# Index-score matmuls batched by head pair, with odd heads' split halves swapped, across the tensor, scalar and vector streams

A Trainium2 kernel in raw Bass, reviewed for correctness before it was run.

## The reference

~~~python
import jax, jax.numpy as jnp
from jax import lax
import numpy as np
D_MODEL = 1024
BATCH = 1
SEQ = 2048
DEPTH = 1
C_CONV = 512
CONV_WIDTH = 31
N_HEADS = 8
HEAD_DIM = 64
H_IDX = 8
D_IDX = 64
TOPK_MAX = 256
Q_BLOCK = 128
D_FF = 2816
N_BRANCH = 2
RMS_EPS = 1e-6
LN_EPS = 1e-5
IN_SIZES = (2 * C_CONV, N_HEADS * HEAD_DIM, HEAD_DIM, HEAD_DIM, H_IDX * D_IDX, D_IDX, H_IDX, N_BRANCH * D_MODEL)
N_IN = 2 * C_CONV + N_HEADS * HEAD_DIM + 2 * HEAD_DIM + H_IDX * D_IDX + D_IDX + H_IDX + N_BRANCH * D_MODEL
kernel_name = "hybrid_conformer_conv_dsa_gated_block"
def _rmsnorm(x, g):
    x32 = x.astype(jnp.float32)
    y = x32 * lax.rsqrt(jnp.mean(x32 * x32, axis=-1, keepdims=True) + RMS_EPS)
    return (y * g.astype(jnp.float32)).astype(x.dtype)
def _layernorm(x, g, b):
    x32 = x.astype(jnp.float32)
    mu = jnp.mean(x32, axis=-1, keepdims=True)
    xc = x32 - mu
    y = xc * lax.rsqrt(jnp.mean(xc * xc, axis=-1, keepdims=True) + LN_EPS)
    return (y * g.astype(jnp.float32) + b.astype(jnp.float32)).astype(x.dtype)
def _alibi_slopes(n):
    return jnp.exp2(-8.0 * jnp.arange(1, n + 1, dtype=jnp.float32) / n)
def _split_cols(u):
    parts, off = [], 0
    for sz in IN_SIZES:
        parts.append(u[..., off:off + sz])
        off += sz
    return parts
def _conv_module(u, conv_w, conv_b, ln_g, ln_b, w_pw_out):
    a, gt = u[..., :C_CONV], u[..., C_CONV:]
    h = a * jax.nn.sigmoid(gt)
    h = lax.conv_general_dilated(
        h, conv_w[:, None, :].astype(h.dtype), window_strides=(1,),
        padding=[(CONV_WIDTH - 1, 0)],
        dimension_numbers=('NWC', 'WIO', 'NWC'), feature_group_count=C_CONV) + conv_b
    h = jax.nn.silu(_layernorm(h, ln_g, ln_b))
    return h @ w_pw_out
def _dsa_attention(q, k, v, q_idx, k_idx, w_idx, slopes):
    B, L = q.shape[0], q.shape[1]
    topk = min(TOPK_MAX, L // 4)
    nb = L // Q_BLOCK
    def to_blocks(a):
        return jnp.moveaxis(a.reshape((B, nb, Q_BLOCK) + a.shape[2:]), 1, 0)
    s_pos = jnp.arange(L)
    gather = jax.vmap(lambda table, ii: table[ii])
    def block(xs):
        start, qb, qib, wb = xs
        t = start + jnp.arange(Q_BLOCK)
        causal = s_pos[None, :] <= t[:, None]
        rel = jax.nn.relu(jnp.einsum('bqhd,bsd->bqhs', qib, k_idx))
        score = jnp.einsum('bqh,bqhs->bqs', wb, rel).astype(jnp.float32)
        score = jnp.where(causal[None], score, -jnp.inf)
        _, idx = lax.top_k(score, topk)
        k_sel = gather(k, idx)
        v_sel = gather(v, idx)
        att = jnp.einsum('bqhd,bqkd->bhqk', qb, k_sel).astype(jnp.float32) * (HEAD_DIM ** -0.5)
        dist = (t[None, :, None] - idx).astype(jnp.float32)
        att = att - slopes[None, :, None, None] * dist[:, None]
        valid = (idx <= t[None, :, None])[:, None]
        att = jnp.where(valid, att, -jnp.inf)
        p = jax.nn.softmax(att, axis=-1).astype(v.dtype)
        return jnp.einsum('bhqk,bqkd->bqhd', p, v_sel)
    starts = jnp.arange(nb, dtype=jnp.int32) * Q_BLOCK
    out = lax.map(block, (starts, to_blocks(q), to_blocks(q_idx), to_blocks(w_idx)))
    return jnp.moveaxis(out, 0, 1).reshape(B, L, N_HEADS * HEAD_DIM)
def setup_inputs(seed: int = 0) -> dict:
    key = jax.random.key(seed)
    ks = jax.random.split(key, 20)
    f32 = jnp.float32
    def nrm(k, shape, fan_in):
        return jax.random.normal(k, shape, f32) * (fan_in ** -0.5)
    def gain(k, shape):
        return 1.0 + 0.02 * jax.random.normal(k, shape, f32)
    return {
        "x": jax.random.normal(ks[0], (BATCH, SEQ, D_MODEL), f32),
        "norm_mix": gain(ks[1], (DEPTH, D_MODEL)),
        "w_in": nrm(ks[2], (DEPTH, D_MODEL, N_IN), D_MODEL),
        "b_gate": 0.02 * jax.random.normal(ks[3], (DEPTH, N_BRANCH * D_MODEL), f32),
        "conv_w": nrm(ks[4], (DEPTH, CONV_WIDTH, C_CONV), CONV_WIDTH),
        "conv_b": 0.02 * jax.random.normal(ks[5], (DEPTH, C_CONV), f32),
        "conv_ln_g": gain(ks[6], (DEPTH, C_CONV)),
        "conv_ln_b": 0.02 * jax.random.normal(ks[7], (DEPTH, C_CONV), f32),
        "w_conv_out": nrm(ks[8], (DEPTH, C_CONV, D_MODEL), C_CONV),
        "w_attn_out": nrm(ks[9], (DEPTH, N_HEADS * HEAD_DIM, D_MODEL), N_HEADS * HEAD_DIM),
        "w_out": nrm(ks[10], (DEPTH, D_MODEL, D_MODEL), D_MODEL),
        "norm_ffn": gain(ks[11], (DEPTH, D_MODEL)),
        "w_ffn_gate": nrm(ks[12], (DEPTH, D_MODEL, D_FF), D_MODEL),
        "w_ffn_up": nrm(ks[13], (DEPTH, D_MODEL, D_FF), D_MODEL),
        "w_ffn_down": nrm(ks[14], (DEPTH, D_FF, D_MODEL), D_FF),
        "norm_final": gain(ks[15], (D_MODEL,)),
    }
def reference(x, norm_mix, w_in, b_gate, conv_w, conv_b, conv_ln_g, conv_ln_b,
              w_conv_out, w_attn_out, w_out, norm_ffn, w_ffn_gate, w_ffn_up,
              w_ffn_down, norm_final):
    B, L, _ = x.shape
    slopes = _alibi_slopes(N_HEADS)
    for layer in range(DEPTH):
        h = _rmsnorm(x, norm_mix[layer])
        u = h @ w_in[layer]
        u_conv, u_q, u_k, u_v, u_qi, u_ki, u_wi, u_g = _split_cols(u)
        y_conv = _conv_module(u_conv, conv_w[layer], conv_b[layer], conv_ln_g[layer],
                              conv_ln_b[layer], w_conv_out[layer])
        q = u_q.reshape(B, L, N_HEADS, HEAD_DIM)
        q_idx = u_qi.reshape(B, L, H_IDX, D_IDX) * (D_IDX ** -0.5)
        w_idx = u_wi * (H_IDX ** -0.5)
        y_attn = _dsa_attention(q, u_k, u_v, q_idx, u_ki, w_idx, slopes) @ w_attn_out[layer]
        g = jax.nn.sigmoid(u_g + b_gate[layer])
        merged = g[..., :D_MODEL] * y_conv + g[..., D_MODEL:] * y_attn
        x = x + merged @ w_out[layer]
        hf = _rmsnorm(x, norm_ffn[layer])
        x = x + (jax.nn.silu(hf @ w_ffn_gate[layer]) * (hf @ w_ffn_up[layer])) @ w_ffn_down[layer]
    return _rmsnorm(x, norm_final)
_drawn_inputs = setup_inputs
def setup_inputs(seed=0):
    import zlib
    import numpy as np
    out = dict(_drawn_inputs(seed))
    spreads = {}
    factors = {'b_gate': 8.0,
     'conv_b': 4.221,
     'conv_ln_g': 6.853,
     'conv_ln_b': 8.0,
     'norm_ffn': 4.074,
     'norm_final': 2.862}
    for name, (base, spread) in spreads.items():
        noise = np.random.default_rng([zlib.crc32(name.encode()), seed]).standard_normal(out[name].shape)
        drawn = base * np.exp(spread * noise) if base else spread * noise
        out[name] = __import__('jax').numpy.asarray(drawn.astype(out[name].dtype))
    for name, factor in factors.items():
        out[name] = (out[name] * factor).astype(out[name].dtype)
    return out
~~~

## The kernel before

This version passed the check below.

Parts that the change does not touch are left out, as marked.

~~~python
import concourse.bass as bass
from concourse import mybir
from concourse.bass import ds
from contextlib import ExitStack
def build_block(nc, A):
    f32, f32r = mybir.dt.float32, mybir.dt.float32r
    i32 = mybir.dt.int32
    ALU, ACT, AX = mybir.AluOpType, mybir.ActivationFunctionType, mybir.AxisListType
    P = 128
    SEQ, D = A["x"].shape[1], A["x"].shape[2]
    CC = A["conv_b"].shape[1]
    TAPS = A["conv_w"].shape[1]
    DFF = A["w_ffn_gate"].shape[2]
    HEADS, DH, TOPK = 8, 64, 256
    RMS_EPS, LN_EPS = 1e-6, 1e-5
    ROWS = 512
    GROUPS = SEQ // ROWS
    RT = ROWS // P
    KD = D // P
    KC = CC // P
    NF = DFF // P
    PARTS = [8, 8, 6]
    assert sum(PARTS) == NF
    SIDE = 7
# ... lines 25 to 28 left out
    MASKED = -3.0e37
    BIG = 1.0e30
    COL_A, COL_GT = 0, CC
    COL_Q = 2 * CC
    COL_KV = COL_Q + HEADS * DH
    COL_QI = COL_KV + 2 * DH
    COL_KIWI = COL_QI + HEADS * DH
    COL_GA = COL_KIWI + DH + HEADS
    COL_GB = COL_GA + D
    N_CONV, N_Q, N_GATE, N_CO = 2 * KC, 2 * HEADS * DH // P, KD, KC
    A_CONV, A_Q = 0, N_CONV
    A_KV = A_Q + N_Q
    A_KIWI = A_KV + 1
    A_GB = A_KIWI + 1
    A_GA = A_GB + N_GATE
    A_CO = A_GA + N_GATE
    KEYS_FIRST = [A_KIWI, *range(A_Q + 4, A_Q + 8), *range(N_CONV), *range(A_Q, A_Q + 4), *range(A_KV, A_KV + 1),
                  *range(A_GB, A_CO + N_CO)]
    LEN = {"A": A_CO + N_CO, "C": HEADS * DH // P + KD, "F": 3 * NF}
    ORDER = [("A", 0), ("C", 0)]
# ... lines 49 to 51 left out
    BASE, TOTAL = {}, 0
# ... lines 53 to 56 left out
    PLACE = {"A": 0, "C": LEN["A"], "F": LEN["A"] + LEN["C"]}
    KEPT = sum(LEN.values())
    PHASE_OF = [ph for ph in ORDER for _ in range(LEN[ph[0]])]
    FRESH = [g == 0 for _, g in PHASE_OF]
    NTH_FRESH = [sum(FRESH[:c]) for c in range(TOTAL)]
    SLOT = [(c - BASE[PHASE_OF[c]]) % (2 if FRESH[c] else 3) for c in range(TOTAL)]
    LANDING = [sum(not FRESH[b] and SLOT[b] == SLOT[c] for b in range(c)) for c in range(TOTAL)]
# ... lines 64 to 77 left out
    def kv_hi_at(g, j):
        if g > 0:
            return (2 * N_Q + 4) * g + 2 * N_Q + 2 * j + 2
        return 2 if j else 2 * N_Q + 4
    def idx_bank(g, n):
        if g == 0:
            return (2 + n) % 4
        return (6, 7, 2, 3, 0, 1)[n % 6] if n < six_banks(g) else (2, 3, 0, 1)[n % 4]
    def idx_held(g, n):
        return max((m for m in range(n) if idx_bank(g, m) == idx_bank(g, n)), default=-1)
    WOVEN = (0, 3, 3, 4)
    def six_banks(g):
        second = next(n for n in range(IDX_UNITS[g]) if 2 * 3 * KD in woven_steps(g, n))
        return second - 3
    def woven_bank(g, q):
        return pair_bank(g - 1, 0, q // 2) + q % 2
    def woven_steps(g, n):
        total, early, late, skip = WOVEN[g] * 3 * KD, 6, 10, 4
        def upto(m):
            if m <= skip:
                return 0
            if m == IDX_UNITS[g]:
                return total
# ... lines 101 to 113 left out
    def side_steps(n):
# ... lines 115 to 118 left out
        return range(KC) if n == first else range(min(at, SIDE * KC), min(at + 2, SIDE * KC))
    def q_bank(g, j):
        return (j + 1) % 4 if g == 0 and j >= 4 else j % 4
    def blocks(g):
        return range(RT * g, RT * g + RT)
    def picks(b):
        return (b + 1) * P > TOPK
    def units(b):
        n = (b + 1) * P
        return [(s, min(512, n - s)) for s in range(0, n, 512)]
    IDX_UNITS = [sum(HEADS * len(units(b)) for b in blocks(g) if picks(b)) for g in range(GROUPS)]
    BITS = 31
    SPLIT = RT // 2
    COUNT_DVE, COUNT_ACT = SEQ - TOPK, SEQ
    PICKED = [sum(picks(b) for b in blocks(g)) for g in range(GROUPS)]
    x_v = A["x"][0].rearrange("(t p) d -> p t d", p=P)
    out_v = A["out"][0].rearrange("(t p) d -> p t d", p=P)
    win_v = A["w_in"][0].rearrange("(k p) n -> p k n", p=P)
    wco_v = A["w_conv_out"][0].rearrange("(k p) n -> p k n", p=P)
    wao_v = A["w_attn_out"][0].rearrange("(k p) n -> p k n", p=P)
# ... lines 139 to 142 left out
    gb_dram = nc.dram_tensor("gate_b_scratch", (GROUPS, P, KD, ROWS), f32, kind="Internal").ap()
    ma_dram = nc.dram_tensor("conv_branch_scratch", (GROUPS, P, KD, ROWS), f32, kind="Internal").ap()
    x1_dram = nc.dram_tensor("x1_scratch", (GROUPS, P, RT, D), f32, kind="Internal").ap()
    kept_dram = nc.dram_tensor("split_weights_scratch", (KEPT, P, 2, 1024), f32, kind="Internal").ap()
    qs_dram = nc.dram_tensor("q_scratch", (GROUPS, P, HEADS, ROWS), f32, kind="Internal").ap()
    ctx = ExitStack()
    with ctx:
        def sb(name, shape, dt):
            return ctx.enter_context(nc.sbuf_tensor(name, shape, dt))
        def region(first, second):
            with nc.sbuf_tensor(*first) as a:
                pass
            return a, sb(*second)
        def sem(name):
            return ctx.enter_context(nc.semaphore(name))
        attn, HT = region(("attn", [P, 2 * KD * ROWS], f32), ("HT", [P, 2, KD, ROWS], f32r))
        GAIN = attn[:, 6 * ROWS:8 * ROWS]
        NY = attn[:, KD * ROWS:2 * KD * ROWS].rearrange("p (t d) -> p t d", t=RT)
# ... lines 161 to 167 left out
        XR, QS = region(("XR", [P, RT, D], f32), ("QS", [P, HEADS, ROWS], f32r))
        YS, QI = region(("YS", [P, RT, D], f32), ("QI", [P, HEADS, ROWS], f32r))
        DIAG = YS[:, 0, 0:2 * P].rearrange("p (t n) -> p t n", t=2)
        M = QI[:, :, :].rearrange("p (m a) n -> p m (a n)", m=2)
        ATS = QI[:, :, :].rearrange("p (m a) n -> p m a n", m=2)
        KH = sb("KH", [P, SEQ], f32r)
        KL = sb("KL", [P, SEQ], f32r)
        IH = sb("IH", [P, SEQ], f32r)
        IL = sb("IL", [P, SEQ], f32r)
        VV = sb("VV", [P, SEQ // P, 2, DH], f32r)
        WS = sb("WS", [P, 2, 2, 1024], f32r)
        RAW, W3 = region(("RAW", [P, 2, 1024], f32), ("W3", [P, 2, 1024], f32r))
        TMP, PT = region(("TMP", [P, 4, 512], f32), ("PT", [P, 2, 2, 512], f32r))
        W_SIZE = KC * (ROWS + TAPS - 1) + KC * ROWS + KD * ROWS
        W, WR = region(("W", [P, W_SIZE], f32), ("WR", [P, W_SIZE], f32r))
        XA = W[:, 0:RT * D].rearrange("p (t d) -> p t d", t=RT)
        VECTORS = (RT + 2) * D
        GW = ROWS + TAPS - 1
        GLU = W[:, 0:KC * GW].rearrange("p (c n) -> p c n", c=KC)
        ACC = W[:, KC * GW:KC * GW + KC * ROWS].rearrange("p (c n) -> p c n", c=KC)
        PAIRSUM = [GLU[:, c, 0:ROWS] for c in range(KC)]
        SWISH = [WR[:, at:at + KC * ROWS].rearrange("p (c n) -> p c n", c=KC) for at in (0, KC * GW)]
        SGA = W[:, KC * GW + KC * ROWS:].rearrange("p (c n) -> p c n", c=KD)
        XF = W[:, KC * GW + KC * ROWS:].rearrange("p (t d) -> p t d", t=RT)
        SC = W[:, 0:RT * SEQ].rearrange("p (t n) -> p t n", t=RT)
        SC0 = probs[:, 0:RT * 2 * ROWS].rearrange("p (t n) -> p t n", t=RT)[:, :, ROWS:2 * ROWS]
        GB = W[:, 0:KD * ROWS].rearrange("p (c n) -> p c n", c=KD)
        MA = W[:, KD * ROWS:2 * KD * ROWS].rearrange("p (c n) -> p c n", c=KD)
        HIST = sb("HIST", [P, KC, TAPS - 1], f32)
# ... lines 197 to 218 left out
        PS = ctx.enter_context(nc.psum_tensor("PS", [P, 8, 512], f32))
        TAPSUM = PS[:, 4:8, :]
        SIDE_PROD = probs[:, 2 * RT * ROWS:2 * RT * ROWS + 2 * ROWS].rearrange("p (s n) -> p s n", s=2)
        V_MIX, V_FFN, V_BG, V_CB, V_LG, V_LB = 0, 8, 16, 32, 36, 40
# ... lines 223 to 282 left out
        PAIRS = RT * HEADS // 2
# ... lines 284 to 290 left out
        PT_BASE = [sum(len(slots(a)[0]) for a in range(g)) for g in range(GROUPS)]
        def parts_of(g):
            return (g + 2) // 2
        PART_BASE = [sum(2 * PAIRS * parts_of(a) for a in range(g)) for g in range(GROUPS)]
# ... lines 295 to 304 left out
        EXP_BASE = [sum((4 if halved(a) else 2) * PAIRS for a in range(g)) for g in range(GROUPS)]
        WHOLE = sum(PAIRS for a in range(GROUPS) if not halved(a))
# ... lines 307 to 319 left out
        MASK_BASE = [sum((RT - 1) * (a + 1) for a in range(g)) for g in range(GROUPS + 1)]
# ... lines 321 to 647 left out
        def _(act):
            def hi(c, slot):
# ... lines 650 to 653 left out
                if n >= 2:
                    act.wait_ge(w_used, before(c, slot) + 1)
                    act.wait_ge(w_kept[slot], 16 * (n // 2))
                nc.scalar.activation(WS[:, slot, 0, :], RAW[:, slot, :], ACT.Copy).then_inc(w_hi, 1)
            def used(c):
                act.wait_ge(w_used, c + 1)
# ... lines 660 to 676 left out
            def root_table():
                act.wait_ge(eps_ready, 1)
                nc.scalar.activation(den[:, 0, 0:1], eps[:, :], ACT.Sqrt)
            def scale_third(first, src, dst):
                act.wait_ge(factors_ready, first + 1)
                nc.scalar.activation(dst[:, 2, :], src[:, 2, :], ACT.Copy, scale=ssq[:, 2, 2:3]).then_inc(third_scaled, 1)
            def roots(n, pair):
                act.wait_ge(ssq_done, RT * n + 2 * pair + 2)
                nc.scalar.activation(ssq[:, 2, 2 * pair:2 * pair + 2], ssq[:, 0, 2 * pair:2 * pair + 2], ACT.Sqrt, scale=1.0 / D,
                                     bias=eps[:, :]).then_inc(root_done, 1)
            def scale_rows(n, src, dst):
                act.wait_ge(sqrt_done, 2 * n - 1)
                nc.scalar.activation(ssq[:, 2, 0:4], ssq[:, 1, 0:4], ACT.Sqrt).then_inc(sqrt_done, 1)
                act.wait_ge(rstd_done, n)
                for t in range(RT):
                    nc.scalar.activation(dst[:, t, :], src[:, t, :], ACT.Copy, scale=ssq[:, 2, t:t + 1]).then_inc(xn_ready, 1)
            def transposed_hi(n, dst, vec, ks, bank0):
                for i, k in enumerate(ks):
                    act.wait_ge(xt_psum, KD * n + k + 1)
                    nc.scalar.activation(dst[:, 0, k, :], PS[:, bank0 + i, :], ACT.Copy,
                                         scale=vcol[:, vec + k:vec + k + 1]).then_inc(t_hi, 1)
            for ph, g in ORDER:
                c0 = BASE[ph, g]
                if ph == "A":
                    if g == 0:
# ... lines 702 to 707 left out
                        act.wait_ge(vec_psum, 1)
                        nc.scalar.activation(vcol[:, :], PS[:, 0, 0:44], ACT.Copy).then_inc(vec_ready, 1)
                        nc.scalar.activation(cw[:, :, 0:TAPS], PS[:, 1, 0:KC * 32].rearrange("p (c k) -> p c k", c=KC)[:, :, 0:TAPS],
                                             ACT.Copy).then_inc(vec_ready, 1)
                        scale_third(0, XA, XA)
                        act.wait_ge(vec_ready, 2)
# ... lines 714 to 723 left out
                    def side_products(n):
                        for m in side_steps(n) if g == 0 else range(0):
# ... lines 726 to 728 left out
                            to = ACC[:, c, :] if m < KC else SIDE_PROD[:, m % 2, :]
                            nc.scalar.activation(to, GLU[:, c, k:k + ROWS], ACT.Copy, scale=cw[:, c, k:k + 1]).then_inc(side_prod, 1)
                    def q_copies(j):
                        c = c0 + place_in(g, A_Q + j)
                        dst = QS if j < 4 else QI
                        used(c)
                        if j == 0 and g > 0:
                            act.wait_ge(x1_out, 16 * g)
                        if j == 4 and g > 0:
                            act.wait_ge(w_used, BASE["C", g - 1] + KC)
                        for e in range(2):
                            h = 2 * (j % 4) + e
                            scale = 2.0 ** (h + 1) * DH ** -0.5 if j < 4 else 1.0
                            nc.scalar.activation(dst[0:DH, h, :], PS[DH * e:DH * e + DH, q_bank(g, j), :], ACT.Copy,
                                                 scale=scale).then_inc(q_hi, 1)
                        hi(c + 2, c % 2)
                        side_products(c - c0)
                    def kv_copies(j):
                        c = c0 + place_in(g, A_KIWI if j else A_KV)
                        dst = IH if j else KH
                        bank = 0 if g == 0 else j
                        used(c)
                        for e in range(2):
                            nc.scalar.activation(dst[DH * e:DH * e + DH, ROWS * g:ROWS * g + ROWS], PS[0:DH, bank, :],
                                                 ACT.Copy).then_inc(q_hi, 1)
                        nc.scalar.activation(TMP[:, 2 + j, :], PS[:, bank, :], ACT.Copy,
                                             scale=1.0 if j == 0 else HEADS ** -0.5).then_inc(kv_copied, 1)
                        hi(c + 2, c % 2)
                        side_products(c - c0)
                    def index_relus():
                        nonlocal idx_done
                        start = idx_done
                        for b in blocks(g):
                            if not picks(b):
                                continue
                            for h in range(HEADS):
                                for s, w in units(b):
                                    n = idx_done - start
                                    act.wait_ge(idx_psum, idx_done + 1)
                                    if idx_done >= 4:
                                        act.wait_ge(idx_sum, idx_done - 3)
                                    nc.scalar.activation(TMP[:, idx_done % 4, 0:w], PS[:, idx_bank(g, n), 0:w],
                                                         ACT.Relu, scale=DH ** -0.5).then_inc(idx_relu, 1)
                                    idx_done += 1
                                    for q in range(2 if g == 1 else 0):
                                        if 3 * KD * (q + 1) - 1 in woven_steps(g, n - 1):
                                            used(BASE["F", 0] + q)
                                            hi(BASE["F", 0] + q + 2, q)
                    if g == 0:
# ... lines 778 to 782 left out
                        hi(place_in(0, 0) + 2, place_in(0, 0) % 2)
                        act.wait_ge(idx_sum, idx_done)
                    for c in range(KC):
                        at = c0 + place_in(g, 2 * c)
# ... lines 787 to 807 left out
                    if g == 0:
                        nc.scalar.activation(HIST[:, :, :], GLU[:, :, ROWS:GW], ACT.Copy).then_inc(hist_kept, 1)
                    for d in range(KD):
                        c = c0 + A_GB + d
# ... lines 812 to 823 left out
                    nc.scalar.activation(VV[:, RT * g:RT * g + RT, 0, :],
                                         PS[:, 2, :].rearrange("p (t d) -> p t d", t=RT)[:, :, DH:2 * DH], ACT.Copy).then_inc(v_hi, 1)
                    for d in range(KD):
                        c = c0 + A_GA + d
# ... lines 828 to 843 left out
                        elif d == KD - 2:
                            for c in range(KC):
# ... lines 846 to 848 left out
                                act.wait_ge(sw_done, KC * g + c + 1)
                                nc.scalar.activation(SWISH[0][:, c, :], ACC[:, c, :], ACT.Copy).then_inc(sw_hi, 1)
                    for q in range(N_CO):
                        c = c0 + A_CO + q
# ... lines 853 to 863 left out
                elif ph == "C":
                    table, at = slots(g)
                    held, lag = ways(g)
                    U = g + 1
                    def bc_copy(k):
# ... lines 869 to 873 left out
                        if halved(g):
                            act.wait_ge(att_done, 2 * n)
                            nc.scalar.activation(pvl_one, PS[DH:P, 6 + n % 2, 0:2 * P], ACT.Copy)
                            nc.scalar.activation(pvb, PS[:, 6 + n % 2, 0:3 * P], ACT.Copy).then_inc(bc_done, 1)
                            return
                        if n >= 2:
                            act.wait_ge(att_done, 2 * (n - 1))
                        nc.scalar.activation(pvl[:, n % 2, :], PS[DH:P, 6 + n % 2, 0:2 * P], ACT.Copy)
                        nc.scalar.activation(bcs[:, n % 2, :], PS[:, 6 + n % 2, 2 * P:3 * P], ACT.Copy).then_inc(bc_done, 1)
                    def exponential(i, e, k0, k1):
                        row = prob(g, i, e)[:, k0 * P:k1 * P]
# ... lines 885 to 892 left out
                    for i in range(PAIRS + lag):
                        for e in range(2):
                            banks = at[i - lag, e] if i >= lag else range(0)
                            for u, k in enumerate(banks):
                                w = table[k][2] * 2 * P
                                act.wait_ge(pt_psum, PT_BASE[g] + k + 1)
                                if k >= 4:
                                    moved = place(k, len(table)) != k % 4
                                    act.wait_ge(pt_used, PT_BASE[g] + (len(table) - 3 if moved else k - 3))
                                nc.scalar.activation(pt_hl(g, k, len(table), 0, w), PS[:, 4 + k % 2, 0:w], ACT.Copy).then_inc(pt_hi, 1)
                                bc_copy(k - 3)
                                if u == 0:
# ... lines 905 to 915 left out
                    for j in range(HEADS // 2):
                        if j == HEADS // 2 - 1:
                            bc_copy(len(table) - 1)
                        act.wait_ge(att_done, 2 * (PAIRS * (g + 1) - HEADS // 2 + j + 1))
                        nc.scalar.activation(ATS[:, 0, j, :], att_j(j), ACT.Copy).then_inc(at_hi, 1)
                    act.dma_start(XR[:, :, :], x_v[:, RT * g:RT * g + RT, :]).then_inc(xr_in, 16)
                    if g > 0:
                        act.wait_ge(y_out, 16 * RT * g)
                    for q in range(KC):
# ... lines 925 to 927 left out
                        for e in range(2):
                            d = 2 * q + e
                            act.wait_ge(mg_sum, KD * g + d + 1)
                            nc.scalar.activation(HT[:, 0, d, :], PS[:, d, :], ACT.Copy).then_inc(mg_hi, 1)
                    for q in range(KD):
                        c = c0 + KC + q
# ... lines 934 to 955 left out
                else:
# ... lines 957 to 972 left out
                    for p, n in enumerate(PARTS):
# ... lines 974 to 1007 left out
                        if not last_part:
                            if y_done:
                                act.wait_ge(y_added, 2 * y_done)
                            for i, t in enumerate(range(RT - 1, -1, -1)):
# ... lines 1012 to 1016 left out
                                nc.scalar.activation(YS[:, t, :], PS[:, 2 * t:2 * t + 2, :].rearrange("p a n -> p (a n)"),
                                                     ACT.Copy).then_inc(y_copied, 1)
                                y_done += 1
                        parts += 1
                        c0 += n
                    if g + 1 == GROUPS:
# ... lines 1023 to 1033 left out
                        def scaled(t, at):
                            act.wait_ge(row_factor, t + 1)
                            act.wait_ge(row_gained, t + 1)
                            nc.scalar.activation(YS[:, t, at], YS[:, t, at], ACT.Copy, scale=ssq[:, 2, 4 + t:5 + t]).then_inc(rows_scaled, 1)
                        for t in range(RT - 1):
                            row_square(t, XR[:, t, :], t)
# ... lines 1040 to 1057 left out
        def _(dve):
# ... lines 1059 to 1065 left out
            def rstd_rows(n):
# ... lines 1067 to 1074 left out
                nc.vector.tensor_tensor(out=y, in0=y, in1=t, op=ALU.mult).then_inc(rstd_done, 1)
            def factors(n, pair):
                first = 0 if n == 0 else 1
                at = slice(2 * pair, 2 * pair + 2)
                ms, y, t = ssq[:, 1, at], ssq[:, 2, at], m8[:, 0:2]
                dve.wait_ge(ssq_done, RT * n + 2 * pair + 2)
                chained(nc.vector.tensor_scalar(ms, ssq[:, 0, at], 1.0 / D, RMS_EPS, ALU.mult, ALU.add))
                dve.wait_ge(root_done, 2 * first + pair + 1)
                chained(nc.vector.reciprocal(y, y))
                chained(nc.vector.tensor_tensor(out=t, in0=y, in1=y, op=ALU.mult))
                chained(nc.vector.tensor_tensor(out=t, in0=t, in1=ms, op=ALU.mult))
                chained(nc.vector.tensor_scalar(t, t, -0.5, 1.5, ALU.mult, ALU.add))
                return nc.vector.tensor_tensor(out=y, in0=y, in1=t, op=ALU.mult)
            def scaled_pairs(n, src, dst):
                first = 0 if n == 0 else 1
                chained(factors(n, 0))
                for r in range(2):
                    nc.vector.tensor_scalar(DIAG[:, r, :], ident[:, :], ssq[:, 2, r:r + 1], None, ALU.mult).then_inc(diag_ready, 1)
                factors(n, 1).then_inc(factors_ready, 1)
                dve.wait_ge(factors_ready, first + 1)
                nc.vector.tensor_scalar(dst[:, 3, :], src[:, 3, :], ssq[:, 2, 3:4], None, ALU.mult).then_inc(fourth_scaled, 1)
            def transposed_lo(n, dst, vec, ks, bank0):
                for i, k in enumerate(ks):
                    dve.wait_ge(t_hi, n * KD + k + 1)
# ... lines 1099 to 1101 left out
            MARKS = 4
# ... lines 1103 to 1175 left out
            for ph, g in ORDER:
                c0 = BASE[ph, g]
                if ph == "A":
# ... lines 1179 to 1193 left out
                        dve.wait_ge(sig_done, KC * g + c + 1)
                        nc.vector.tensor_tensor(out=GLU[:, c, TAPS - 1:GW], in0=PS[:, conv_bank(g, 2 * c + 1), :], in1=TMP[:, c % 2, :],
                                                op=ALU.mult).then_inc(glu_done, 1)
                    def q_lo(j):
                        dst = QS if j < 4 else QI
                        for e in range(2):
                            h = 2 * (j % 4) + e
                            scale = 2.0 ** (h + 1) * DH ** -0.5 if j < 4 else 1.0
                            dve.wait_ge(q_hi, q_hi_at(g, j, e))
                            ins = nc.vector.scalar_tensor_tensor(out=dst[DH:2 * DH, h, :], in0=PS[DH * e:DH * e + DH, q_bank(g, j), :],
                                                                 scalar=scale, in1=dst[0:DH, h, :].bitcast(f32), op0=ALU.mult,
                                                                 op1=ALU.subtract)
                        ins.then_inc(q_free, 1)
                    def kv_lo(j):
                        hi_t, lo_t = (IH, IL) if j else (KH, KL)
                        dve.wait_ge(q_hi, kv_hi_at(g, j))
                        dve.wait_ge(kv_copied, 2 - j if g == 0 else 2 * g + j + 1)
                        for e in range(2):
                            cols = slice(ROWS * g, ROWS * g + ROWS)
                            ins = nc.vector.tensor_tensor(out=lo_t[DH * e:DH * e + DH, cols], in0=PS[0:DH, 0 if g == 0 else j, :],
                                                          in1=hi_t[0:DH, cols].bitcast(f32), op=ALU.subtract)
                        ins.then_inc(q_free, 1)
                    def index_rows():
                        nonlocal idx_done
                        for t, b in enumerate(blocks(g)):
                            n = (b + 1) * P
                            if t == 2 and g > 0:
                                for s in range(2):
                                    dve.wait_ge(ma_out[s], 16 * (g + 1) * KD // 2)
                            if not picks(b):
                                chained(nc.vector.memset(keys(g, t, 0, n), 0.0))
                                chained(nc.vector.tensor_scalar(keys(g, t, n - P, P), upper[:, :], 0.0, None, ALU.is_lt))
                                continue
                            nu = len(units(b))
                            for h in range(HEADS):
                                for u, (s, w) in enumerate(units(b)):
                                    dve.wait_ge(idx_relu, idx_done + 1)
                                    src = TMP[:, idx_done % 4, 0:w]
                                    if h == 0:
                                        nc.vector.tensor_scalar(keys(g, t, s, w), src, wi[:, t, h:h + 1], None,
                                                                ALU.mult).then_inc(idx_sum, 1)
                                    else:
                                        dve.wait_ge(idx_sum, idx_done - nu + 1)
                                        nc.vector.scalar_tensor_tensor(out=keys(g, t, s, w), in0=src, scalar=wi[:, t, h:h + 1],
                                                                       in1=keys(g, t, s, w), op0=ALU.mult,
                                                                       op1=ALU.add).then_inc(idx_sum, 1)
                                    idx_done += 1
                            dve.wait_ge(idx_sum, idx_done)
                            chained(nc.vector.tensor_tensor(out=keys(g, t, n - P, P), in0=keys(g, t, n - P, P), in1=upper[:, :], op=ALU.add))
                            if split_counts(g):
                                to = COUNT_DVE if t < SPLIT else COUNT_ACT
                                if n < to:
                                    chained(nc.vector.memset(SC[:, t, n:to], MASKED))
                    chosen = [(t, b) for t, b in enumerate(blocks(g)) if picks(b)]
                    def count_rows(op, step):
                        for t, b in chosen:
                            n = (b + 1) * P
# ... lines 1251 to 1266 left out
                    TURNS = 3 if split_counts(g) else len(chosen) + 2
# ... lines 1268 to 1314 left out
                    def search_end():
                        count_rows(ALU.is_gt, chained)
                        nc.vector.tensor_scalar(room[:, :], count[:, :], -1.0, float(TOPK), ALU.mult, ALU.add).then_inc(topk_done, 1)
                        if marks_ahead(g):
                            dve.wait_ge(topk_done, g + 1)
                            for t, b in enumerate(blocks(g)):
                                for u in range(len(units(b)) if t else 0):
                                    for step in range(MARKS):
                                        mark(t, b, u, step)
                    def search_turns(first, last):
                        for i in range(first, last):
                            turns[0] = 0
# ... lines 1327 to 1446 left out
                elif ph == "C":
                    table, at = slots(g)
                    held, lag = ways(g)
                    U = g + 1
# ... lines 1451 to 1557 left out
                else:
                    dve.wait_ge(y_added, 2 * RT * (len(PARTS) - 1) * (g + 1))
                    if g + 1 < GROUPS:
                        first_mask(g + 1)
                    if g + 1 == GROUPS:
                        def row_sum(t, at, n):
                            if n:
                                dve.wait_ge(y_psum, (RT - 1) * (len(PARTS) * (g + 1) - 1) + n)
                            else:
                                dve.wait_ge(w_used, c0 + LEN["F"])
# ... lines 1568 to 1599 left out
                    for t in range(RT):
                        if t < 2:
                            dve.wait_ge(y_psum, (RT - 1) * (len(PARTS) * (g + 1) - 1) + t + 1)
                        else:
                            dve.wait_ge(w_used, c0 + LEN["F"])
# ... lines 1605 to 1607 left out
        def _(pe):
# ... lines 1609 to 1614 left out
            def vectors():
# ... lines 1616 to 1619 left out
                ins.then_inc(vec_psum, 1)
            def transposed_pairs(n, src, dst):
                first = 0 if n == 0 else 1
                for k in [*range(2, KD), 0, 1]:
# ... lines 1624 to 1626 left out
                    for t in range(2):
                        pe.wait_ge(diag_ready, 2 * first + t + 1)
                        mm(PS[:, k, t * P:(t + 1) * P], src[:, t, k * P:(k + 1) * P], DIAG[:, t, :], start=True, stop=True)
                pe.wait_ge(third_scaled, first + 1)
                pe.wait_ge(fourth_scaled, first + 1)
                for k in range(KD):
                    for t in range(2, RT):
# ... lines 1634 to 1640 left out
            def col_chunk(c, bank, src, ready=None, ready_at=0):
# ... lines 1642 to 1649 left out
                ins.then_inc(w_used, 1)
            def chunk_step(c, bank, src, i):
                if i == 0:
                    arrived(c)
# ... lines 1654 to 1682 left out
            def final_row_chunks(c, src, k, row_done):
# ... lines 1684 to 1686 left out
                arrived(c + 1)
                row_of(c + 1, src, k + 1, 0, False, True).then_inc(row_done, 1)
                row_of(c + 1, src, k + 1, 1, False, True).then_inc(row_done, 1)
                for t in range(2, RT - 1):
                    row_of(c, src, k, t, False, False)
                    row_of(c + 1, src, k + 1, t, False, True).then_inc(row_done, 1)
                row_of(c, src, k, RT - 1, False, False, range(1))
                row_of(c + 1, src, k + 1, RT - 1, False, True, range(1)).then_inc(row_done, 1)
                row_of(c, src, k, RT - 1, False, False, range(1, 2)).then_inc(w_used, 1)
                row_of(c + 1, src, k + 1, RT - 1, False, True, range(1, 2)).then_inc(w_used, 1)
            def row_of(c, src, k, t, first, last, halves=range(2)):
                for part in range(2):
                    lhs = src[:, part, k, t * P:(t + 1) * P]
# ... lines 1700 to 1703 left out
                return ins
            def row_chunk(c, src, k, first, last, order, row_done=None, held_by=None):
                arrived(c)
                for t in order:
# ... lines 1708 to 1715 left out
            for ph, g in ORDER:
                c0 = BASE[ph, g]
                if ph == "A":
# ... lines 1719 to 1722 left out
                    for k in range(KD if g > 0 else 0):
                        pe.wait_ge(x1_done, RT * (g - 1) + k // 2 + 1)
                        transposed(norm_a(g), XA, k, k)
                    def index_scores():
                        nonlocal idx_done
                        start = idx_done
                        for t, b in enumerate(blocks(g)):
                            if not picks(b):
                                continue
                            for h in range(HEADS):
                                for s, w in units(b):
                                    n = idx_done - start
                                    if g == 0 and n < 3:
                                        pe.wait_ge(q_free, 4 + 1 + 2 + n)
                                    if g == 0 and n == 3:
                                        pe.wait_ge(wi_copied, 1)
                                    if g > 0 and n in (2, 4):
                                        pe.wait_ge(ma_done, KD * g + (6, 8)[n // 4])
                                    held = idx_held(g, n)
                                    if held >= 0:
                                        pe.wait_ge(idx_relu, start + held + 1)
                                    o, lhs = PS[:, idx_bank(g, n), 0:w], QI[:, h, t * P:(t + 1) * P]
                                    mm(o, lhs, IH[:, s:s + w], start=True, stop=False)
                                    mm(o, QI[0:DH, h, t * P:(t + 1) * P], IL[0:DH, s:s + w], start=False, stop=True).then_inc(idx_psum, 1)
                                    idx_done += 1
                                    if g > 0:
                                        first = BASE["F", g - 1]
                                        for i in woven_steps(g, n):
                                            if i == 0 and h_done:
                                                pe.wait_ge(sg_done, h_done)
                                            elif i == 3 * KD and h_done:
                                                pe.wait_ge(up_done, h_done)
                                            elif i == 2 * 3 * KD:
                                                pe.wait_ge(idx_relu, start + six_banks(g))
                                            chunk_step(first + i // (3 * KD), woven_bank(g, i // (3 * KD)), HF, i % (3 * KD))
                                    if g == 0:
                                        for i in early_steps(n):
                                            chunk_step(place_in(0, 0), conv_bank(0, 0), HT, i)
                    if g == 0:
                        col_chunk(c0, 0, HT, t_ready, 0)
                        for j in range(4, N_Q):
                            if j == N_Q - 1:
                                pe.wait_ge(q_free, 4 + 1)
                            col_chunk(c0 + place_in(0, A_Q + j), q_bank(0, j), HT)
# ... lines 1767 to 1772 left out
                    for c in range(KC):
                        for e in range(1 if g == 0 and c == 0 else 0, 2):
                            if g > 0:
                                pe.wait_ge(glu_done, KC * g + c - 1)
                            elif c == 2:
                                pe.wait_ge(idx_relu, idx_done)
                            col_chunk(c0 + place_in(g, 2 * c + e), conv_bank(g, 2 * c + e), HT, t_ready if g > 0 and c == 0 and e == 0 else None,
                                      KD * norm_a(g))
# ... lines 1781 to 1849 left out
                elif ph == "C":
# ... lines 1851 to 1854 left out
                    U = g + 1
# ... lines 1856 to 1872 left out
                    def values(k):
# ... lines 1874 to 1891 left out
                        if k0 + tiles == end + 1:
                            pe.wait_ge(rsb_spread, n + 1)
                            mm(PS[:, 6 + n % 2, 2 * P:3 * P], rsb[:, n % 2, :], ident[:, :], start=True, stop=True).then_inc(pv_psum, 1)
                    for i in range(PAIRS + lag):
                        for e in range(2):
# ... lines 1897 to 1934 left out
                else:
                    for p, n in enumerate(PARTS):
                        ahead = WOVEN[g + 1] if p == 0 and g < GROUPS - 1 else 0
                        for j in range(ahead // 2, n):
# ... lines 1939 to 1949 left out
                            if p and j == 0:
                                pe.wait_ge(y_copied, RT * ((len(PARTS) - 1) * g + p - 1) + 1)
                            col_chunk(c0 + 2 * j, bank, HF, t_ready if bank == 0 else None, KD * norm_f(g))
                            if read:
# ... lines 1954 to 1969 left out
_INS = ["x", "norm_mix", "w_in", "b_gate", "conv_w", "conv_b", "conv_ln_g", "conv_ln_b", "w_conv_out", "w_attn_out",
        "w_out", "norm_ffn", "w_ffn_gate", "w_ffn_up", "w_ffn_down", "norm_final"]
def kernel(**inputs):
# ... lines 1973 to 1977 left out
    for name in _INS:
        a = np.ascontiguousarray(inputs[name])
        arrays[f"in_{name}"] = a
        aps[name] = nc.dram_tensor(f"in_{name}", a.shape, mybir.dt.from_np(a.dtype), kind="ExternalInput").ap()
    aps["out"] = nc.dram_tensor("out_0", arrays["in_x"].shape, mybir.dt.float32, kind="ExternalOutput").ap()
# ... lines 1983 to 1986 left out
~~~

## The change

The third product of each split index score (high query by low key) contracts over only 64 partitions, so half of the array idles while it runs. The change stores odd index heads with the high part in partitions 64–127 and the low part in 0–63. It then issues the short products of an even and an odd head back to back on opposite row halves and in different PSUM banks. Units are taken in batches of up to two heads by two key spans, and the scalar and vector streams follow the same order. The six-bank rotation now ends on a multiple of 12 so that it joins the four-bank rotation cleanly.

~~~diff
--- before.py
+++ after.py
@@ -87,9 +87,9 @@
         return max((m for m in range(n) if idx_bank(g, m) == idx_bank(g, n)), default=-1)
     WOVEN = (0, 3, 3, 4)
     def six_banks(g):
         second = next(n for n in range(IDX_UNITS[g]) if 2 * 3 * KD in woven_steps(g, n))
-        return second - 3
+        return (second - 3) // 12 * 12
     def woven_bank(g, q):
         return pair_bank(g - 1, 0, q // 2) + q % 2
     def woven_steps(g, n):
         total, early, late, skip = WOVEN[g] * 3 * KD, 6, 10, 4
@@ -125,8 +125,13 @@
         return (b + 1) * P > TOPK
     def units(b):
         n = (b + 1) * P
         return [(s, min(512, n - s)) for s in range(0, n, 512)]
+    def idx_batches(b):
+        us = units(b)
+        for pair in range(HEADS // 2):
+            for u in range(0, len(us), 2):
+                yield [(2 * pair + e, s, w) for e in range(2) for s, w in us[u:u + 2]]
     IDX_UNITS = [sum(HEADS * len(units(b)) for b in blocks(g) if picks(b)) for g in range(GROUPS)]
     BITS = 31
     SPLIT = RT // 2
     COUNT_DVE, COUNT_ACT = SEQ - TOPK, SEQ
@@ -738,9 +743,10 @@
                             act.wait_ge(w_used, BASE["C", g - 1] + KC)
                         for e in range(2):
                             h = 2 * (j % 4) + e
                             scale = 2.0 ** (h + 1) * DH ** -0.5 if j < 4 else 1.0
-                            nc.scalar.activation(dst[0:DH, h, :], PS[DH * e:DH * e + DH, q_bank(g, j), :], ACT.Copy,
+                            at = DH * e if j >= 4 else 0
+                            nc.scalar.activation(dst[at:at + DH, h, :], PS[DH * e:DH * e + DH, q_bank(g, j), :], ACT.Copy,
                                                  scale=scale).then_inc(q_hi, 1)
                         hi(c + 2, c % 2)
                         side_products(c - c0)
                     def kv_copies(j):
@@ -760,12 +766,13 @@
                         start = idx_done
                         for b in blocks(g):
                             if not picks(b):
                                 continue
-                            for h in range(HEADS):
-                                for s, w in units(b):
+                            for batch in idx_batches(b):
+                                first = idx_done
+                                for m, (h, s, w) in enumerate(batch):
                                     n = idx_done - start
-                                    act.wait_ge(idx_psum, idx_done + 1)
+                                    act.wait_ge(idx_psum, first + (1 if m == 0 else len(batch) - 1 if m < len(batch) - 1 else len(batch)))
                                     if idx_done >= 4:
                                         act.wait_ge(idx_sum, idx_done - 3)
                                     nc.scalar.activation(TMP[:, idx_done % 4, 0:w], PS[:, idx_bank(g, n), 0:w],
                                                          ACT.Relu, scale=DH ** -0.5).then_inc(idx_relu, 1)
@@ -1199,10 +1206,12 @@
                         for e in range(2):
                             h = 2 * (j % 4) + e
                             scale = 2.0 ** (h + 1) * DH ** -0.5 if j < 4 else 1.0
                             dve.wait_ge(q_hi, q_hi_at(g, j, e))
-                            ins = nc.vector.scalar_tensor_tensor(out=dst[DH:2 * DH, h, :], in0=PS[DH * e:DH * e + DH, q_bank(g, j), :],
-                                                                 scalar=scale, in1=dst[0:DH, h, :].bitcast(f32), op0=ALU.mult,
+                            at = DH * e if j >= 4 else 0
+                            ins = nc.vector.scalar_tensor_tensor(out=dst[DH - at:2 * DH - at, h, :],
+                                                                 in0=PS[DH * e:DH * e + DH, q_bank(g, j), :], scalar=scale,
+                                                                 in1=dst[at:at + DH, h, :].bitcast(f32), op0=ALU.mult,
                                                                  op1=ALU.subtract)
                         ins.then_inc(q_free, 1)
                     def kv_lo(j):
                         hi_t, lo_t = (IH, IL) if j else (KH, KL)
@@ -1223,22 +1232,23 @@
                             if not picks(b):
                                 chained(nc.vector.memset(keys(g, t, 0, n), 0.0))
                                 chained(nc.vector.tensor_scalar(keys(g, t, n - P, P), upper[:, :], 0.0, None, ALU.is_lt))
                                 continue
-                            nu = len(units(b))
-                            for h in range(HEADS):
-                                for u, (s, w) in enumerate(units(b)):
+                            added = {}
+                            for batch in idx_batches(b):
+                                for h, s, w in batch:
                                     dve.wait_ge(idx_relu, idx_done + 1)
                                     src = TMP[:, idx_done % 4, 0:w]
                                     if h == 0:
                                         nc.vector.tensor_scalar(keys(g, t, s, w), src, wi[:, t, h:h + 1], None,
                                                                 ALU.mult).then_inc(idx_sum, 1)
                                     else:
-                                        dve.wait_ge(idx_sum, idx_done - nu + 1)
+                                        dve.wait_ge(idx_sum, added[s])
                                         nc.vector.scalar_tensor_tensor(out=keys(g, t, s, w), in0=src, scalar=wi[:, t, h:h + 1],
                                                                        in1=keys(g, t, s, w), op0=ALU.mult,
                                                                        op1=ALU.add).then_inc(idx_sum, 1)
                                     idx_done += 1
+                                    added[s] = idx_done
                             dve.wait_ge(idx_sum, idx_done)
                             chained(nc.vector.tensor_tensor(out=keys(g, t, n - P, P), in0=keys(g, t, n - P, P), in1=upper[:, :], op=ALU.add))
                             if split_counts(g):
                                 to = COUNT_DVE if t < SPLIT else COUNT_ACT
@@ -1728,11 +1738,12 @@
                         start = idx_done
                         for t, b in enumerate(blocks(g)):
                             if not picks(b):
                                 continue
-                            for h in range(HEADS):
-                                for s, w in units(b):
-                                    n = idx_done - start
+                            for batch in idx_batches(b):
+                                first = idx_done - start
+                                for m, (h, s, w) in enumerate(batch):
+                                    n = first + m
                                     if g == 0 and n < 3:
                                         pe.wait_ge(q_free, 4 + 1 + 2 + n)
                                     if g == 0 and n == 3:
                                         pe.wait_ge(wi_copied, 1)
@@ -1740,22 +1751,28 @@
                                         pe.wait_ge(ma_done, KD * g + (6, 8)[n // 4])
                                     held = idx_held(g, n)
                                     if held >= 0:
                                         pe.wait_ge(idx_relu, start + held + 1)
-                                    o, lhs = PS[:, idx_bank(g, n), 0:w], QI[:, h, t * P:(t + 1) * P]
-                                    mm(o, lhs, IH[:, s:s + w], start=True, stop=False)
-                                    mm(o, QI[0:DH, h, t * P:(t + 1) * P], IL[0:DH, s:s + w], start=False, stop=True).then_inc(idx_psum, 1)
-                                    idx_done += 1
+                                    mm(PS[:, idx_bank(g, n), 0:w], QI[:, h, t * P:(t + 1) * P], IH[:, s:s + w], start=True, stop=False)
+                                half = len(batch) // 2
+                                for u in range(half):
+                                    for e in range(2):
+                                        h, s, w = batch[u + half * e]
+                                        rows = slice(DH * e, DH * e + DH)
+                                        mm(PS[:, idx_bank(g, first + u + half * e), 0:w], QI[rows, h, t * P:(t + 1) * P],
+                                           IL[rows, s:s + w], start=False, stop=True).then_inc(idx_psum, 1)
+                                idx_done += len(batch)
+                                for n in range(first, first + len(batch)):
                                     if g > 0:
-                                        first = BASE["F", g - 1]
+                                        chunk0 = BASE["F", g - 1]
                                         for i in woven_steps(g, n):
                                             if i == 0 and h_done:
                                                 pe.wait_ge(sg_done, h_done)
                                             elif i == 3 * KD and h_done:
                                                 pe.wait_ge(up_done, h_done)
                                             elif i == 2 * 3 * KD:
                                                 pe.wait_ge(idx_relu, start + six_banks(g))
-                                            chunk_step(first + i // (3 * KD), woven_bank(g, i // (3 * KD)), HF, i % (3 * KD))
+                                            chunk_step(chunk0 + i // (3 * KD), woven_bank(g, i // (3 * KD)), HF, i % (3 * KD))
                                     if g == 0:
                                         for i in early_steps(n):
                                             chunk_step(place_in(0, 0), conv_bank(0, 0), HT, i)
                     if g == 0:
~~~

## The check

The check is the build for the chip, then a run in the instruction-level simulator with its race detector on. The run must end, and the outputs must be finite and agree with the reference within bounds. The ways it can end:

A. it passes
B. a data race: two accesses to the same memory (SBUF, PSUM or DRAM) that nothing orders, a PSUM bank conflict among them
C. a semaphore race: a wait that different increments can meet, or an increment or clear that is not ordered with a wait and can change what the wait sees
D. deadlock or hang: instructions wait on each other for ever, whether the build finds the cycle, the simulator stops, or the run times out
E. NaN or inf turns up in an output or on the way
F. wrong values: finite, but they differ from the reference by more than the check allows
G. a read of memory that was never written or still holds another tile's data, or an access out of bounds
H. the build refuses the kernel: no space, an operand or instruction that the hardware rules do not allow, or a check of the builder such as low-precision accumulation
I. the chip stops the program with an error

## The review, before the run

**Operand layout.** For `j >= 4`, ACT writes the high part at `at = DH * e`. DVE reads it there and writes the low part at `DH - at`, so odd heads hold low in 0–63 and high in 64–127. The 128-row product against `IH` is unaffected, because `kv_copies` writes the same high key to both halves. The short product uses `QI[rows, h]` with `IL[rows]`. `kv_lo` fills both halves of `IL` (`lo_t[DH * e:DH * e + DH, cols]`), so partitions 64–127 are written. Head parity matches: `h = 2 * (j % 4) + e` in the writer, `2 * pair + e` in the batch. `QS` keeps `at = 0`.

**Ordering of QI.** DVE still waits on `q_hi` before each low write, and `q_free` still follows the `e = 1` write. In group 0 the waits for 7, 8 and 9 precede the first reads. Batches there are two heads of one unit, so unit order is unchanged.

**idx_psum counts.** In a batch of four, increments come in the order m0, m2, m1, m3. ACT waits for first+1, +3, +3, +4. Unit m1 is the third increment, so +3 is needed; m2 is the second, so +3 is more than enough. A batch of two gives +1, +2. All increments come from the tensor engine, whose matmuls finish in program order (the Trainium skill, "TensorE: Matmul & The Clock Gate").

**PSUM banks.** All first products of a batch are issued before any short product, so two units of one batch in one bank would deadlock on `held`. Four consecutive units differ mod 4 and mod 6. At a switch on 12k, the last four old units use 2, 3, 0, 1 and the next four use 2, 3, 0, 1 again, so any window of four is distinct. Batches of 4 (groups 1 and 3) and of 4+2 (group 2) put a boundary exactly at 12k. Each paired short product goes to a different bank, so the two row halves never write one bank together. `start=True` clears only its own bank.

**Early switch.** `six_banks` only shrinks, so the wait before woven step 48 covers exactly the units that used banks 6 and 7. If it became 0, unit 0 would take bank 2 before the `ma_done` wait at `n == 2`. That needs step 48 before unit 15. The rest of `upto` is not shown, but about 72 steps over 60 units (groups 1, 2) or 96 over 124 (group 3) puts step 48 far later. This is the least certain point.

**Deadlock with weaving.** In group 1, ACT after relu n waits for a chunk ending in `woven_steps(g, n - 1)`. That batch reaches at most unit n+2, whose bank in the four-bank rotation was held by n-2, already done. The step-48 wait concerns units in batches already issued. The third chunk's conversion on ACT is triggered a chunk earlier. No cycle.

**First uses.** The `ma_done` waits at n = 2 and 4 still precede banks 2/3 and 0/1. Unit 0 now completes only after the first of them. Relus appear to follow the merge work, so this should only delay. The `wi_copied` wait at n = 3 is similar, and the relu into TMP slot 3 still follows it through `idx_psum`.

**DVE sums.** `added[s]` holds the 1-based count of the last sum on that span. Head 0 always comes first per span, heads are added in order 0–7, so the arithmetic is unchanged. TMP reuse (`idx_sum >= idx_done - 3`) still fits four slots in the shared order.

**Build.** Both matmul operands start at partition 64 with 64 rows, a legal row tile. The DVE operation has one PSUM and one SBUF input, both now starting at 64 for odd heads. `first` was renamed `chunk0` where it would clash; DVE's `n` is not overwritten.

**Least trust:** `six_banks` through the unseen part of `woven_steps`, then matmuls at row 64 in float32r.

A 84%, B 5%, C 2%, D 4%, E 0.5%, F 2%, G 0.5%, H 1.5%, I 0.5%.

Forecast: A.

## The result

The version passed the check.

## An earlier try

An earlier version of this change deadlocked:

~~~text
DeadlockException: Deadlock detected!
simulate(): machine quiescent with 41 timeline(s) still parked — deadlock:
  core 0 I-11838: parked on SemWait { wait: SyncWait { sync_type: semaphore, id: 175, ant_name: Some("idx_relu"), wait_mode: sem_ge_imm, wait_value: Some(241), wait_reg: None }, receive_overhead_ns: 7 }
  core 0 I-11840: parked on DeviceAcquire { device: Engine { engine: DVE, component: WAIT_STAGE }, role: OTHER, parts: DeviceParts { mask: 65535, mode: 0 } }
  core 0 I-11842: parked on DeviceAcquire { device: Engine { engine: DVE, component: WAIT_STAGE }, role: OTHER, parts: DeviceParts { mask: 65535, mode: 0 } }
  core 0 I-2367: parked on SemWait { wait: SyncWait { sync_type: semaphore, id: 215, ant_name: Some("silu_done"), wait_mode: sem_ge_imm, wait_value: Some(45), wait_reg: None }, receive_overhead_ns: 8 }
  core 0 I-25141: parked on DeviceAcquire { device: Engine { engine: PE, component: WAIT_STAGE }, role: OTHER, parts: DeviceParts { mask: 65535, mode: 0 } }
  core 0 I-25141: parked on SemWait { wait: SyncWait { sync_type: semaphore, id: 175, ant_name: Some("idx_relu"), wait_mode: sem_ge_imm, wait_value: Some(242), wait_reg: None }, receive_overhead_ns: 29 }
[cut]
~~~

From that version to this one:

~~~diff
--- before.py
+++ after.py
@@ -82,19 +82,19 @@
     def idx_bank(g, n):
         if g == 0:
             return (2 + n) % 4
         return (6, 7, 2, 3, 0, 1)[n % 6] if n < six_banks(g) else (2, 3, 0, 1)[n % 4]
     def idx_held(g, n):
         return max((m for m in range(n) if idx_bank(g, m) == idx_bank(g, n)), default=-1)
     WOVEN = (0, 3, 3, 4)
     def six_banks(g):
         second = next(n for n in range(IDX_UNITS[g]) if 2 * 3 * KD in woven_steps(g, n))
-        return second - 3
+        return (second - 3) // 12 * 12
     def woven_bank(g, q):
         return pair_bank(g - 1, 0, q // 2) + q % 2
     def woven_steps(g, n):
         total, early, late, skip = WOVEN[g] * 3 * KD, 6, 10, 4
         def upto(m):
             if m <= skip:
                 return 0
             if m == IDX_UNITS[g]:
                 return total
~~~

## Which parts matter

Each of these was run through the same check:

- the change without its part at lines 764 to 1204 (from `for h in range(HEADS):`) of the kernel before: read memory that it had not written, or went out of bounds ("RuntimeError: Attempt to read data for sbuf tensor QI (id: 13) accessed memory that's uninitialized")
- the change without its part at lines 1744 to 1757 (from `o, lhs = PS[:, idx_bank(g, n), 0:w], QI[:, h, t * P:(t + 1) * P]`) of the kernel before: deadlocked ("DeadlockException: Deadlock detected! / simulate(): machine quiescent with 43 timeline(s) still parked — deadlock: /   core 0 I-1511: parked on SemWait { wait: SyncWait { sync_type: semaphore, id: 107, ant_name: Some("w_hi"), wait_mode: sem_ge_imm, wait_value: Some(53), wait_reg: None }, receive_overhead_ns: 35 }")

## Why

**Banks inside a batch.** This is where the earlier try failed. All first products of a batch are issued before any short product, and each first product may wait at `pe.wait_ge(idx_relu, start + held + 1)`. A unit's relu needs its `idx_psum` increment, which comes only from its short product. So a unit held by another unit of its own batch can never proceed.

The log fits this with numbers. Groups 0, 1 and 2 have 16, 64 and 96 units, so group 3 starts at 176. The tensor engine (PE) waits for `idx_relu` 242, which is `held` = 65. The wait for 241 fits the vector engine (DVE) at unit 64. Both units lie in the batch 64–67.

With a switch at 67, unit 65 takes bank 1 (65 % 6 = 5) and unit 67 also takes bank 1 (67 % 4 = 3). A switch at 66 would have parked on 241 instead, because unit 66 would take unit 64's bank 0. In code order, unit 67's first product stands before unit 64's short product. The PE therefore waits for a relu of unit 65, whose short product lies behind that wait.

The only change from that try to this version is `return (second - 3) // 12 * 12`. By the same count the switch moves to 60. Units 56–59 use banks 2, 3, 0, 1 and units 60–63 use them again, each held by a unit of the previous batch. Batches of 4, or of 4 and 2, end on every multiple of 12. Rounding to 6 alone would give 66 and, by the arithmetic, hang again; not run.

**QI halves.** The scalar engine (ACT) writes odd index heads at `dst[at:at + DH, h, :]`, and DVE must read and write the matching halves. The run without lines 764 to 1204 kept the new ACT writes but the old `q_lo`. That reads `dst[0:DH, h, :]`, which the new ACT writes do not fill for odd heads, and the tool reported an uninitialized read of QI. The error does not name the reader, and the part left out also holds the ACT relu waits, so it says nothing about those.

**Increment order.** In a batch of four, short products finish in the order m0, m2, m1, m3. ACT waits for first+1, +3, +3 and +4. Had m1 waited for +2, m2's increment would have satisfied it and ACT could have read a bank before its short product; not run. The full version passed with the race detector on.

**DVE sums.** `dve.wait_ge(idx_sum, added[s])` follows the last sum on the same key span, whatever units lie between. Heads still add in order 0–7 per span.

**Names.** `chunk0` replaces `first` for the woven chunks. The run without lines 1744 to 1757 puts the old `first = BASE["F", g - 1]` inside the loop that computes `n = first + m`, so in later groups n is wrong from a batch's second unit on. That run deadlocked; the one parked wait printed is on `w_hi`. The overwritten name is a likely cause, but the run also restores the old matmul order, so it does not isolate either.

**Not settled.** Part of `woven_steps` is left out, so the switch at 67 is inferred from the log. The switch points of groups 1 and 2 are not shown; the earlier try got past both groups. No run tries another rounding.

## On a chip

The simulator pass does not show that a chip overlaps the paired short products or gains time from them. The Trainium skill ("PSUM — Partial Sum Buffer") says that writes from different row tiles into one bank and quadrant at the same time raise an error or give wrong sums; the code gives each pair different banks. Nothing shown covers float32r row tiles starting at row 64 on silicon.

## The review in hindsight

The forecast was right. The deciding step was "two units of one batch in one bank would deadlock on `held`", followed by the check that four consecutive units stay distinct across a switch at a multiple of 12. That is the cycle the earlier try's wait values fit, so the review closed the right suspicion before this version was run.

Two details were loose. "about 72 steps over 60 units (groups 1, 2)" fits only group 1: it has 64 units, less the skip of 4, while group 2 has 96. The conclusion that step 48 comes well after unit 15 does not suffer. The wait before step 48 was said to cover "exactly the units that used banks 6 and 7". It covers every unit below the switch, which is more than those.

The least trust went to `six_banks` becoming zero. The sharper risk in the same function was a switch point that puts two units of one batch in one bank, and the review handled that under PSUM banks.

## What to carry to other kernels

When work that was done one unit at a time is issued in batches, check that no member of a batch waits for a buffer that only another member of the same batch can free. Do this with numbers at every place where the rotation of buffers changes, since each rotation alone may be safe and the seam between them not. When completions come out of order within a batch, rewrite each consumer's count against the actual order of increments, and move every reader and writer of a changed layout together.
